# A change to a kernel

A Trainium2 kernel in raw Bass. Each change is traced through the code before it is run; then its result is given, and at the end why.

## The inputs

From the reference program:

~~~python
D_MODEL = 1024
BATCH = 1
SEQ = 256
DEPTH = 1
DEC_BATCH = 8
DEC_SEQ = 1
PAST_LEN = 2048
PAGE_SIZE = 128
BRANCH_W = D_MODEL // 2
SWA_HEAD_DIM = 64
SWA_HEADS = BRANCH_W // SWA_HEAD_DIM
SWA_KV_HEADS = 2
WINDOW = 128
SWA_BLOCK = 128
GDN_HEAD_DIM = 128
GDN_HEADS = BRANCH_W // GDN_HEAD_DIM
CONV_WIDTH = 4
GDN_CHUNK = 64
MEM_LEN = 256
MEM_HEADS = 4
MEM_HEAD_DIM = BRANCH_W // MEM_HEADS
N_BRANCH = 3
N_EXPERTS = 32
TOP_K = 4
D_FF = D_MODEL
SWIGLU_LIMIT = 7.0
SWIGLU_ALPHA = 1.702
MOE_BLOCK = 128
EPS = 1e-6
SWA_Q_W = SWA_HEADS * SWA_HEAD_DIM
SWA_KV_W = SWA_KV_HEADS * SWA_HEAD_DIM
GDN_W = GDN_HEADS * GDN_HEAD_DIM
GDN_CONV_W = 3 * GDN_W
MEM_W = MEM_HEADS * MEM_HEAD_DIM
GATE_W = N_BRANCH * D_MODEL
IN_SPLITS = (SWA_Q_W, SWA_KV_W, SWA_KV_W, GDN_W, GDN_W, GDN_W, GDN_W, GDN_HEADS, GDN_HEADS, MEM_W, GATE_W)
IN_WIDTH = sum(IN_SPLITS)
IN_OFFSETS = tuple(int(o) for o in np.cumsum(IN_SPLITS)[:-1])
kernel_name = 'hybrid_swa_gdn_mem_moe_step'
~~~

The reference program's inputs, by name, type and shape:

~~~text
x_prompt: float32 [1, 256, 1024]
x_sample: float32 [8, 1, 1024]
cache_swa_k: float32 [1, 8, 128, 2, 64]
cache_swa_v: float32 [1, 8, 128, 2, 64]
state_gdn: float32 [1, 8, 4, 128, 128]
state_conv: float32 [1, 8, 3, 1536]
cache_mem_k: float32 [1, 8, 256, 4, 128]
cache_mem_v: float32 [1, 8, 256, 4, 128]
mem_prompt: float32 [1, 256, 1024]
ln1_gain: float32 [1, 1024]
w_in: float32 [1, 1024, 6408]
q_norm_swa: float32 [1, 64]
k_norm_swa: float32 [1, 64]
swa_sinks: float32 [1, 8]
conv_w: float32 [1, 4, 1536]
a_log: float32 [1, 4]
dt_bias: float32 [1, 4]
gdn_norm: float32 [1, 128]
q_norm_mem: float32 [1, 128]
k_norm_mem: float32 [1, 128]
mem_norm: float32 [1, 1024]
w_mem_kv: float32 [1, 1024, 1024]
w_branch: float32 [1, 3, 512, 1024]
w_out: float32 [1, 1024, 1024]
ln2_gain: float32 [1, 1024]
w_router: float32 [1, 1024, 32]
b_router: float32 [1, 32]
w_mlp1: float32 [1, 32, 1024, 2048]
b_mlp1: float32 [1, 32, 2048]
w_mlp2: float32 [1, 32, 1024, 1024]
b_mlp2: float32 [1, 32, 1024]
~~~

## The kernel

This version passes the check below. Parts that the changes do not touch are left out, as marked.

~~~python
from contextlib import ExitStack
import concourse.bass as bass
from concourse import mybir
F32 = mybir.dt.float32
BF16 = mybir.dt.bfloat16
I32 = mybir.dt.int32
U32 = mybir.dt.uint32
ALU = mybir.AluOpType
ACT = mybir.ActivationFunctionType
AX = mybir.AxisListType.X
P = 128
D = 1024
# ... lines 13 to 62 left out
CHAINS = {
# ... lines 64 to 72 left out
    "pe_memory": [("ms_q_ps", 1), ("ms_qb", 8), ("ms_rows", 1), ("ms_pT_ps", 1), ("ms_o_ps", 8), ("ms_oT", 2)],
# ... lines 74 to 97 left out
def build_program(nc, ctx, A, O):
# ... lines 99 to 104 left out
    def sem(name):
        if name not in where:
            return handle(name)
        chain, i = where[name]
        signalled[name] = signalled.get(name, 0) + 1
        for before_it, count in CHAINS[chain][:i]:
            assert signalled.get(before_it, 0) == count, (name, before_it)
        assert signalled[name] <= CHAINS[chain][i][1], name
        return handle(chain)
# ... lines 114 to 125 left out
    arena = ctx.enter_context(nc.sbuf_tensor("arena", [P, ARENA], F32))
# ... lines 127 to 135 left out
    ident, ones, tri_strict = take(P), take(P), take(P)
# ... lines 137 to 191 left out
    B = [ctx.enter_context(nc.psum_tensor(f"bank{i}", [P, 512], F32)) for i in range(8)]
# ... lines 193 to 323 left out
    pick8 = grid(Kn_flat, P)
    q_nat8 = cols(Vm_flat, 0, 512)
# ... lines 326 to 375 left out
    def bc(v, n):
        return v.unsqueeze(len(v.shape)).broadcast_to([*v.shape, n])
# ... lines 378 to 454 left out
    def _(pool):
        def step(ins):
            link(pool, "pool_step", ins)
        step(pool.memset(arena[:, 0:3 * P], 1.0))
        step(pool.affine_select(out=ident, in_=ident, compare_op=ALU.is_equal, fill=0.0, base=0,
# ... lines 460 to 462 left out
        step(pool.affine_select(out=tri_incl, in_=tri_incl, compare_op=ALU.is_ge, fill=0.0, base=0,
                                pattern=[[1, P]], channel_multiplier=-1))
        step(pool.affine_select(out=tri_strict, in_=tri_strict, compare_op=ALU.is_gt, fill=0.0, base=0,
                                pattern=[[1, P]], channel_multiplier=-1))
        d16 = diag16.rearrange("p (a b) -> p a b", b=16)
        step(pool.affine_select(out=d16, in_=d16, compare_op=ALU.is_ge, fill=0.0, base=0,
                                pattern=[[-16, 8], [0, 16]], channel_multiplier=1))
        step(pool.affine_select(out=d16, in_=d16, compare_op=ALU.is_ge, fill=0.0, base=15,
                                pattern=[[16, 8], [0, 16]], channel_multiplier=-1))
        b64 = blk64.rearrange("p (a b) -> p a b", b=64)
        step(pool.affine_select(out=b64, in_=b64, compare_op=ALU.is_ge, fill=0.0, base=0,
                                pattern=[[-64, 2], [0, 64]], channel_multiplier=1))
# ... lines 475 to 479 left out
        step(pool.affine_select(out=neg_dist[:, 0:P], in_=neg_dist[:, 0:P], compare_op=ALU.is_ge, fill=NEG, base=0,
                                pattern=[[-1, P]], channel_multiplier=1))
        step(pool.affine_select(out=neg_dist[:, P:3 * P], in_=neg_dist[:, P:3 * P], compare_op=ALU.is_ge, fill=NEG,
                                base=P, pattern=[[-1, 2 * P]], channel_multiplier=1))
        step(pool.affine_select(out=neg_dist[:, P:3 * P], in_=neg_dist[:, P:3 * P], compare_op=ALU.is_ge, fill=NEG,
                                base=0, pattern=[[1, 2 * P]], channel_multiplier=-1))
# ... lines 486 to 542 left out
    def _(pe):
        def mm(out, lhsT, rhs, start=True, stop=True):
            return nc.tensor.matmul(out, lhsT, rhs, start=start, stop=stop, skip_group_check=True)
        def tr(out, in_):
            n = in_.shape[0]
            return nc.tensor.transpose(out, in_, ident[0:n, 0:n])
# ... lines 549 to 567 left out
        for c, (a, n) in enumerate(TOK):
            ins = mm(B[4][:, a:a + n], rs_col[0:n, c:c + 1].broadcast_to([n, P]), ident[0:n, 0:n])
        ins.then_inc(sem("rs_b"), 1)
        def turn_mem():
            pe.wait_ge(*at("mem_landed", 16))
            pe.wait_ge(*at("rsm_inv", 1))
            for c in range(2):
                ins = mm(B[4][:, P * c:P * c + P], rs_col[:, 3 + c:4 + c].broadcast_to([P, P]), ident)
# ... lines 576 to 594 left out
        def late(n, after=None, blocks=range(KD), scores=None):
# ... lines 596 to 751 left out
        late(14, after=10, blocks=range(0, 2))
# ... lines 753 to 774 left out
        late(16, after=14)
        pe.wait_ge(*at("ss_p", 1))
        mm(B[3][:, 0:64], ss_pb[0:64, :], ident[0:64, 0:64])
# ... lines 778 to 793 left out
        for c in range(2):
            for h in range(H_G):
                ins = mm(B[3 + c][:, P * h:P * h + P], beta_n[:, c, h:h + 1].broadcast_to([P, P]), ident)
# ... lines 797 to 828 left out
                for h in range(H_G):
                    m = 4 * c + h
                    out = bank[:, P * h:P * h + P]
                    ins = tr(out, inv[a][:, m, :]) if kind == "turn" else mm(out, inv[a][:, m, :], inv[b][:, m, :])
                ins.then_inc(sem("inv_ps"), 1)
            if s == 0:
                pe.wait_ge(*at("gd_kdec", 2))
                late(17)
            else:
                n, q = 18 + (s - 1) // 4, (s - 1) % 4
                late(n, after=n - 2 if n > 18 else None, blocks=range(2 * q, 2 * q + 2))
        for c in range(2):
            pe.wait_ge(*at(*inverse_out(len(INVERSE) - 1, c)))
        pe.wait_ge(*at("gd_vbeta", 2))
        def per_head(bank, left, right, name, **kw):
            for h in range(H_G):
                ins = mm(bank[:, P * h:P * h + P], left(h), right(h), **kw)
            if name:
                ins.then_inc(sem(name), 1)
        pe.wait_ge(*at("late_out", 23))
        T_inv = inv[3]
        per_head(B[1], lambda h: T_inv[:, h, :], lambda h: v_beta[:, h, :], "gd_v0")
        late(23, blocks=range(0, 2))
        pe.wait_ge(*at("gd_v0_evac", 1))
        per_head(B[2], lambda h: k_dec[:, h, :], lambda h: v_new[:, h, :], "gd_s1")
        per_head(B[3], lambda h: v_new[:, h, :], lambda h: intra[:, h, :], "gd_o0")
        late(23, blocks=range(2, 4))
        pe.wait_ge(*at("gd_s1_evac", 1))
        per_head(B[4], lambda h: cv[:, 4 + h, P:2 * P], lambda h: s_one[:, h, :], "gd_ks")
        late(23, blocks=range(4, 6))
        pe.wait_ge(*at("gd_r", 1))
        per_head(B[1], lambda h: T_inv[:, 4 + h, :], lambda h: r_new[:, h, :], "gd_v1")
        late(23, blocks=range(6, 8))
        pe.wait_ge(*at("gd_v1_evac", 1))
        for h in range(H_G):
            mm(B[5][:, P * h:P * h + P], s_one[:, h, :], q_dec[:, h, :], stop=False)
            ins = mm(B[5][:, P * h:P * h + P], v_new[:, h, :], intra[:, 4 + h, :], start=False)
        ins.then_inc(sem("gd_o1"), 1)
        per_head(B[2], lambda h: k_dec[:, 4 + h, :], lambda h: v_new[:, h, :], "gd_s2")
        stay_awake(B[0], 3, T)
        pe.wait_ge(*at("gdn_state_ready", 1))
        pe.wait_ge(*at("gs_kq", 1))
        for i in range(32):
            if i % 16 == 0:
                has_landed(pe, PC_STATE + i // 16)
            g, j = i % 4, i // 4
            ins = mm(B[j // 4][32 * g:32 * g + 32, P * (j % 4):P * (j % 4) + P], gs[:, 2 * i:2 * i + 32],
                     slot(PC_STATE + i // 16)[:, P * (i % 16):P * (i % 16) + P])
        ins.then_inc(sem("gs_ps"), 1)
        mm(B[2][:, 0:32], ones, gs_qk)
        mm(B[2][:, 32:96], ones[0:8, :], gs_dg[0:8, :]).then_inc(sem("gs_sums"), 1)
        late(24)
        pe.wait_ge(*at("gs_half_dve", 1))
        pe.wait_ge(*at("gs_half_act", 1))
        for j in range(8):
            ins = tr(B[5 + j // 4][:, P * (j % 4):P * (j % 4) + P], gs_by_row[:, P * j:P * j + P])
        ins.then_inc(sem("gs_back"), 1)
        late(25, after=24)
        pe.wait_ge(*at("gs_v", 1))
        tr(B[2][:, 0:P], vn_copies)
        tr(B[2][:, P:2 * P], k_copies).then_inc(sem("gs_rows"), 1)
        late(26, after=25)
        pe.wait_ge(*at("late_out", 24))
        for j in range(8):
            t, g = j // 4, j % 4
            if g == 0:
                pe.wait_ge(*at("gs_mask", t + 1))
            if j == 7:
                late(27, after=26, blocks=range(0, 4))
                pe.wait_ge(*at("gs_state_ready", 1))
            mm(B[OUTER_BANKS[j]][:, :], gs_nat[32 * g:32 * g + 32, P:2 * P],
               vn_mask[t][32 * g:32 * g + 32, :, :].rearrange("p a b -> p (a b)")).then_inc(sem("gs_outer"), 1)
        late(27, after=26, blocks=range(4, 8))
        pe.wait_ge(*at("gs_state_ready", 8))
        for h in range(H_M):
            ins = tr(B[0][0:NB, P * h:P * h + P], qm[:, h, 2 * P:T])
        ins.then_inc(sem("ms_q_ps"), 1)
        norm_sums(3, ones, sq3)
        pe.wait_ge(*at("hn_rt", 21))
        pe.wait_ge(*at("ms_q", 1))
# ... lines 909 to 915 stand in the diff
        pe.wait_ge(*at("late_out", 28))
        pe.wait_ge(*at("ms_s", 4))
        pe.wait_ge(*at("ms_s_act", 4))
        for c in range(2):
            ins = tr(B[0][0:32, P * c:P * c + P], ms_T[:, 32 * c:32 * c + 32])
        ins.then_inc(sem("ms_rows"), 1)
        branch(1, [2, 3])
        pe.wait_ge(*at("ms_p", 1))
        for c in range(2):
            ins = tr(B[1][:, 32 * c:32 * c + 32], ms[0:32, P * c:P * c + P])
        ins.then_inc(sem("ms_pT_ps"), 1)
        branch(1, [4])
        pe.wait_ge(*at("ms_pT", 1))
        for b in range(NB):
            i = PC_MV + b // 2
            has_landed(pe, i)
            v = grid(slot(i), 512)
            for c in range(2):
                ins = mm(B[2 + b // 4][32 * (b % 4):32 * (b % 4) + 32, :], ms_pT[:, 32 * c:32 * c + 32],
                         v[:, 2 * (b % 2) + c, :], start=(c == 0), stop=(c == 1))
            ins.then_inc(sem("ms_o_ps"), 1)
        branch(1, [5])
        for j in range(2):
            pe.wait_ge(*at("ms_o_evac", j + 1))
            for h in range(H_M):
                ins = tr(B[j][:, P * h:P * h + P], ms_pv[:, j, P * h:P * h + P])
            ins.then_inc(sem("ms_oT"), 1)
        branch(1, [6, 7])
        pe.wait_ge(*at("ms_done", 1))
        branch(2)
        def router_round(i):
            pe.wait_ge(*at("x1", 4 * i + 4))
            for k in range(4 * i, 4 * i + 4):
                g = 32 * (k % 4)
                ins = mm(B[5][g:g + 32, 0:T], w_rt[:, k, :], xT[:, k, :], start=(i == 0), stop=(i == 1))
            ins.then_inc(sem("lg_ps"), 1)
        def square_round(i):
            pe.wait_ge(*at("ln_sq", 4 * i + 6))
            for k in range(4 * i, 4 * i + 4):
                g = 32 * (k % 4)
                ins = mm(B[6][g:g + 32, 0:T], ones[:, 0:32], G[:, k, :], start=(i == 0), stop=(i == 1))
            ins.then_inc(sem("sq_ps"), 1)
        def rows_of_h2(c, j):
            a, n = TOK[c]
            pe.wait_ge(*at("gain_x", 4 * j + 4))
            for k in range(4):
                ins = tr(B[H2_BANKS[c][j]][0:n, P * k:P * k + P], hT[:, 4 * j + k, a:a + n])
            ins.then_inc(sem("h2_nat_ps"), 1)
        pe.wait_ge(*at("merged", 24))
        for d in range(8):
            i = PC_OUT + d // 2
            has_landed(pe, i)
            w = grid(slot(i), 256)
            if d >= 4:
                pe.wait_ge(*at("x1", d - 3))
            for k in range(KD):
                ins = mm(B[d % 4][:, 0:T], w[:, k, P * (d % 2):P * (d % 2) + P], mT[:, k, :], start=(k == 0), stop=(k == KD - 1))
            ins.then_inc(sem("out_ps"), 1)
        pe.wait_ge(*at("wrt_ready", 1))
        router_round(0)
        pe.wait_ge(*at("x1", 8))
        router_round(1)
        square_round(0)
        square_round(1)
        rows_of_h2(0, 0)
        rows_of_h2(0, 1)
        pe.wait_ge(*at("lgT", 1))
        pe.wait_ge(*at("sqT", 1))
        for c, (a, n) in enumerate(TOK):
            mm(B[4][0:n, 64 * c + 32:64 * c + 33], sqT[:, a:a + n], fold[:, 0:1])
            ins = mm(B[4][0:n, 64 * c:64 * c + 32], lgT[:, a:a + n], fold)
        ins.then_inc(sem("lg_nat"), 1)
        rows_of_h2(1, 0)
        rows_of_h2(1, 1)
        rows_of_h2(2, 0)
        rows_of_h2(2, 1)
        stay_awake(B[5], 2)
        pe.wait_ge(*at("sel", 1))
        for c, (a, n) in enumerate(TOK):
            for i in range(c):
# ... lines 996 to 1148 left out
        def turn_x(c, half):
            a, n = TOK[c]
            for i in range(4):
                mm(OB[half][c][0:n, P * i:P * i + P], xT[:, 4 * half + i, a:a + n], ident, start=(i == 0), stop=False)
# ... lines 1153 to 1178 left out
        def step(ins):
            link(act, "act_step", ins)
# ... lines 1181 to 1280 left out
        step(fn(gt1, gt1, ACT.Ln, bias=1.0))
# ... lines 1282 to 1491 left out
    def _(dve):
        v = nc.vector
        def step(ins):
            link(dve, "dve_step", ins)
# ... lines 1496 to 1533 left out
        for g in range(4):
            for t in range(2):
                a = 36 * g + 16 * t
                v.tensor_copy(own_item[32 * g:32 * g + 32, 4 * t:4 * t + 4], ident[32 * g:32 * g + 32, a:a + 4])
            v.tensor_copy(fold[32 * g:32 * g + 32, :], ident[32 * g:32 * g + 32, 32 * g:32 * g + 32])
# ... lines 1539 to 1549 left out
        v.tensor_tensor(w_rt, w_rt, bc(colp[:, LN2:LN2 + 8], 32), ALU.mult).then_inc(sem("wrt_ready"), 1)
# ... lines 1551 to 1556 left out
        step(v.tensor_tensor(kn8, kn8, bc(stat[:, 8:16], P), ALU.mult))
# ... lines 1558 to 1612 left out
        v.tensor_tensor(mm_s, mm_s, bc(stat[:, 16:24], NP_TOK), ALU.mult).then_inc(sem("mm_p"), 1)
# ... lines 1614 to 1641 left out
        v.tensor_tensor(sw_s3[:, :, 0:P], sw_s3[:, :, 0:P], bc(stat[:, 32:40], P), ALU.mult)
        v.tensor_tensor(sw_s3[:, :, P:3 * P], sw_s3[:, :, P:3 * P], bc(stat[:, 40:48], 2 * P),
# ... lines 1644 to 1654 left out
        v.tensor_tensor(ss_prod3, q_bd3, bc(qsk[:, 4, NP_TOK:T], 8), ALU.mult).then_inc(sem("ss_q"), 1)
# ... lines 1656 to 1674 left out
        step(v.tensor_tensor(ss_o3, grid(B[3][:, 0:64], 8), bc(vsT[:, NP_TOK:T], 8), ALU.mult))
# ... lines 1676 to 1712 left out
        for s, (kind, a, b, what) in enumerate(INVERSE):
            for c in range(1 if what[0] == "copy" else 2):
# ... lines 1715 to 1718 left out
                if what[0] == "parts":
# ... lines 1720 to 1722 left out
                    step(v.tensor_tensor(inv[3][:, g4, :], mid(ident, 4), inv[1][:, g4, :], ALU.subtract))
                    ins = v.tensor_tensor(inv[0][:, g4, :], inv[0][:, g4, :], mid(diag16, 4), ALU.mult)
                elif what[0] == "copy":
                    ins = v.tensor_copy(inv_flat[what[1]][:, own], ps)
                elif what[0] == "add":
                    ins = v.tensor_tensor(inv_flat[what[1]][:, own], inv_flat[what[1]][:, own], ps, ALU.add)
                else:
                    ins = v.tensor_tensor(inv_flat[what[1]][:, own], inv_flat[what[1]][:, own], ps, ALU.subtract)
                ins.then_inc(sem("inv"), 1)
        dve.wait_ge(*at("gd_s1", 1))
        v.tensor_copy(s_one.rearrange("p k n -> p (k n)"), B[2][:, :]).then_inc(sem("gd_s1_evac"), 1)
        dve.wait_ge(*at("gd_o0", 1))
        v.tensor_copy(oT[:, 4:8, 0:P], grid(B[3][:, :], P))
        dve.wait_ge(*at("gd_ks", 1))
        dve.wait_ge(*at("gd_vbeta", 2))
        for h in range(H_G):
            ins = v.scalar_tensor_tensor(r_new[:, h, :], B[4][:, P * h:P * h + P], g_sm[:, 44 + h:45 + h], v_beta[:, 4 + h, :],
                                         ALU.mult, ALU.add)
        ins.then_inc(sem("gd_r"), 1)
        dve.wait_ge(*at("gd_o1", 1))
        step(v.tensor_copy(oT[:, 4:8, P:2 * P], grid(B[5][:, :], P)))
        dve.wait_ge(*at("gd_s2", 1))
        for h in range(H_G):
            ins = v.scalar_tensor_tensor(s_one[:, h, :], s_one[:, h, :], g_sm[:, 28 + h:29 + h], B[2][:, P * h:P * h + P],
                                         ALU.mult, ALU.add)
        ins.then_inc(sem("gdn_state_ready"), 1)
        def by_bh(u):
            return u.rearrange("p h b -> p b h")
        kq4 = gs_kq.rearrange("p (b h) c -> p b h c", h=4)
        ks_, qs_ = cv[:, 4:8, NP_TOK:T], cv[:, 0:4, NP_TOK:T]
        bh = lambda u: u.rearrange("p (b h) -> p b h", h=4)
        dve.wait_ge(*at("gdn_state_ready", 1))
        v.tensor_copy(kq4[:, :, :, 0], by_bh(ks_))
        v.tensor_copy(kq4[:, :, :, 1], by_bh(qs_))
        v.tensor_tensor(bh(gs_qk), by_bh(ks_), by_bh(qs_), ALU.mult)
        dve.wait_ge(*at("gd_v1", 1))
        dg = gs_dg[0:8, :].rearrange("p (s b h) -> p s b h", s=2, h=4)
        v.tensor_tensor(dg[:, 0], bc(ident[0:8, 0:8], 4), mid(beta_n[0:8, 2, :], 8), ALU.mult)
        dve.wait_ge(*at("gs_eg", 1))
        v.tensor_tensor(dg[:, 1], bc(ident[0:8, 0:8], 4), mid(gt1[0:8, 2, :], 8), ALU.mult).then_inc(sem("gs_kq"), 1)
        dve.wait_ge(*at("gs_ps", 1))
        v.tensor_copy(gs_by_row[:, 0:512], B[0][:, :]).then_inc(sem("gs_half_dve"), 1)
        dve.wait_ge(*at("gs_sums", 1))
        step(v.tensor_copy(gs_bc, B[2][:, 0:96]))
        dve.wait_ge(*at("gs_back", 1))
        for j in range(2):
            ins = v.tensor_copy(gs_sq[:, 16 * j:16 * j + 16, :].rearrange("p (j g) c -> p j g c", g=4),
                                B[5 + j][:, :].rearrange("p (j g x) -> p j g x", g=4, x=32)[:, :, :, 0:2])
        step(ins)
        sq = gs_sq
        step(v.tensor_tensor(gs_t, sq[:, :, 0], gs_bc[:, 64:96], ALU.mult))
        step(v.tensor_tensor(bh(gs_t), by_bh(cv[:, 8:12, NP_TOK:T]), bh(gs_t), ALU.subtract))
        step(v.tensor_tensor(gs_vn, gs_t, gs_bc[:, 32:64], ALU.mult))
        step(v.tensor_tensor(gs_bc[:, 0:32], gs_bc[:, 0:32], gs_vn, ALU.mult))
        step(v.tensor_tensor(gs_qk, sq[:, :, 1], gs_bc[:, 64:96], ALU.mult))
        v.tensor_tensor(by_bh(oT[:, 4:8, NP_TOK:T]), bh(gs_qk), bh(gs_bc[:, 0:32]), ALU.add)
        v.tensor_copy(grid(vn_copies, 32), mid(gs_vn, 4))
        v.tensor_copy(grid(k_copies, 32), gs_kq[:, :, 0].unsqueeze(1).broadcast_to([P, 4, 32])).then_inc(sem("gs_v"), 1)
        for j in range(2):
            i = PC_STATE + j
            has_landed(dve, i)
            v.tensor_tensor(s_out3[:, 16 * j:16 * j + 16, :], grid(slot(i), P), bc(gs_bc[:, 64 + 16 * j:80 + 16 * j], P),
                            ALU.mult).then_inc(sem("state_used"), 1)
        dve.wait_ge(*at("gs_rows", 1))
        step(v.tensor_copy(gs_nat, B[2][:, 0:2 * P]))
        for t in range(2):
            v.tensor_tensor(vn_mask[t], mid(gs_nat[:, 0:P], 4), bc(own_item[:, 4 * t:4 * t + 4], P),
                            ALU.mult).then_inc(sem("gs_mask"), 1)
        for j in range(8):
            dve.wait_ge(*at("gs_outer", j + 1))
            dst = s_out[:, 512 * j:512 * j + 512]
            v.tensor_tensor(dst, dst, B[OUTER_BANKS[j]][:, :], ALU.add).then_inc(sem("gs_state_ready"), 1)
        def merge(j, chunks=range(8)):
            n = BRANCHES[j]
            for d in chunks:
                dve.wait_ge(*at("branch", 8 * j + d + 1))
                ps = B[4 + d % 4][:, 0:T]
                if j == 0:
                    v.tensor_tensor(mT[:, d, :], ps, gates[:, 8 * n + d, :], ALU.mult).then_inc(sem("merged"), 1)
                else:
# ... lines 1803 to 1809 stand in the diff
        for b in range(NB):
            i = PC_MK + b // 2
            has_landed(dve, i)
            dve.wait_ge(*at("ms_qb", b + 1))
            if b >= 3 and b % 2:
                dve.wait_ge(*at("ms_s_act", b // 2))
            kb = grid(slot(i)[:, 1024 * (b % 2):1024 * (b % 2) + 1024], 512)
            prod = mk_prod[b % 2]
            v.tensor_tensor(prod.rearrange("p (c h) d -> p c (h d)", c=2), kb, mid(B[1 + b % 2][:, :], 2),
                            ALU.mult).then_inc(sem("ms_mul"), 1)
            if b % 2 == 0:
                dve.wait_ge(*at("ms_mul", b + 1))
                v.reduce_sum(ms_T4[:, :, b, :], prod.rearrange("p (c h) d -> p c h d", c=2), AX).then_inc(sem("ms_s"), 1)
            if b == 0:
                dve.wait_ge(*at("gates", 1))
            merge(0, [b])
            if b % 2 == 0:
                dve.wait_ge(*at("ms_s", b // 2 + 1))
            if b == 3:
                norm_scale(3, lambda i: oT[:, 4 + i, :], lambda i: column(C_GDN))
                dve.wait_ge(*at("hn_done", 21))
                v.tensor_tensor(oT_flat[:, 4 * T:8 * T], oT_flat[:, 4 * T:8 * T], zT_flat, ALU.mult).then_inc(sem("o_ready"), 1)
        dve.wait_ge(*at("ms_rows", 1))
        step(v.tensor_copy(ms[0:32, :], B[0][0:32, 0:256]))
        step(v.tensor_reduce(stat[0:32, 0:1], ms[0:32, :], AX, ALU.max))
        v.tensor_scalar(stat[0:32, 1:2], stat[0:32, 0:1], -(HD_M ** -0.5), None, ALU.mult).then_inc(sem("ms_m"), 1)
        dve.wait_ge(*at("gates", 2))
        merge(1, [0])
        dve.wait_ge(*at("ms_e", 1))
        step(v.reciprocal(stat[0:32, 2:3], stat[0:32, 2:3]))
        v.tensor_scalar(ms[0:32, :], ms[0:32, :], stat[0:32, 2:3], None, ALU.mult).then_inc(sem("ms_p"), 1)
        merge(1, [1])
        dve.wait_ge(*at("ms_pT_ps", 1))
        v.tensor_copy(ms_pT, B[1][:, 0:64]).then_inc(sem("ms_pT"), 1)
        merge(1, [2, 3, 4])
        for j in range(2):
            dve.wait_ge(*at("ms_oT", j + 1))
            for h in range(H_M):
                a = P * h + 16 * j + h
                ins = v.tensor_copy(oT[:, 8 + h, NP_TOK + 4 * j:NP_TOK + 4 * j + 4], B[j][:, a:a + 109:36])
        ins.then_inc(sem("ms_done"), 1)
        merge(1, range(5, 8))
        dve.wait_ge(*at("gates", 3))
        merge(2)
        for d in range(8):
            dve.wait_ge(*at("out_ps", d + 1))
            v.tensor_tensor(xT[:, d, :], xT[:, d, :], B[d % 4][:, 0:T], ALU.add).then_inc(sem("x1"), 1)
        step(v.memset(lg_n, 0.0))
        v.memset(top_flat, 0.0)
        step(v.memset(top_i, 0))
        dve.wait_ge(*at("gdn_stored", 1))
        dve.wait_ge(*at("sq_ps", 2))
        v.tensor_copy(sqT, B[6][:, 0:T]).then_inc(sem("sqT"), 1)
        dve.wait_ge(*at("rs_root", 1))
        v.reciprocal(rs_n[:, 0:2], rs_n[:, 0:2])
        v.reciprocal(rs_n[0:NB, 2:3], rs_n[0:NB, 2:3]).then_inc(sem("rs_ready"), 1)
        dve.wait_ge(*at("rs_ready", 1))
        for c, (a, n) in enumerate(TOK):
            ins = v.scalar_tensor_tensor(lg_n[0:n, c, :], B[4][0:n, 64 * c:64 * c + 32], rs_n[0:n, c:c + 1], brow_b[0:n, :],
                                         ALU.mult, ALU.add)
        step(ins)
        for c, (a, n) in enumerate(TOK):
            ins = v.max(top_v[0:n, c, :], lg_n[0:n, c, :])
        step(ins)
        for c, (a, n) in enumerate(TOK):
            v.max_index(top_i[0:n, c, :], top_v[0:n, c, :], lg_n[0:n, c, :])
        v.tensor_tensor(top_p, top_v[:, :, 0:4], top_v[:, :, 0:1].broadcast_to([P, 3, 4]), ALU.subtract).then_inc(sem("top"), 1)
        dve.wait_ge(*at("top", 1))
        step(v.tensor_copy(top_f, top_i))
        step(v.tensor_tensor(hot4, iota32.unsqueeze(1).unsqueeze(1).broadcast_to([P, 3, 4, 32]), bc(top_f[:, :, 0:4], 32), ALU.is_equal))
        v.tensor_reduce(sel_n, hot4.rearrange("p c k e -> p c e k"), AX, ALU.add).then_inc(sem("sel"), 1)
        dve.wait_ge(*at("top_e", 1))
        dve.wait_ge(*at("moe_ready", 1))
        step(v.tensor_reduce(top_s, top_p, AX, ALU.add))
        step(v.reciprocal(top_s, top_s))
        step(v.tensor_tensor(top_p, top_p, bc(top_s, 4), ALU.mult))
        step(v.tensor_tensor(hot4, hot4, bc(top_p, 32), ALU.mult))
        v.tensor_reduce(gate_n, hot4.rearrange("p c k e -> p c e k"), AX, ALU.add).then_inc(sem("gate_ready"), 1)
        dve.wait_ge(*at("rank", 1))
        v.scalar_tensor_tensor(pos_n[:, 0:2, :], grid(B[5][:, 0:64], 32), 1.0, sel_n[:, 0:2, :], ALU.add, ALU.mult)
# ... lines 1890 to 1925 left out
        def activate(pair, u, half, b1):
# ... lines 1927 to 1930 left out
            v.tensor_tensor(grid(t, BLK), grid(B[2 + half][:, :], BLK), bc(own, BLK), ALU.add).then_inc(sem("e_step"), 1)
# ... lines 1932 to 2027 left out
~~~

## The check

Each version is built for the chip and then run in the instruction-level simulator with its race detector on. The run must end, and the outputs must be finite and agree with the reference within bounds. A version can fail by a data race, a semaphore race, a deadlock, NaN or inf, wrong values, a read of memory that it has not written, or a refusal by the build. The simulator fills memory that was never written with NaN and refuses most reads of bytes that still belong to an earlier tile. The race detector takes semaphore waits and drains, with what follows from them, as order. Queue order serves between TensorE's matmuls and transposes, except in the row-tile case below; on another engine it does not order a compute instruction's write after an earlier compute instruction's read, whatever the distance. It also counts as data races, when nothing orders them, two engines on one PSUM bank and 32-partition quadrant, reads included; two matmuls from different row tiles of one tiling mode into one bank and quadrant; and two Pool instructions in which different Q7 cores both read or both write the same 16 partitions, the cores being counted from each operand's start partition. A wait on an engine's compute instruction covers its earlier compute instructions. Most reads of SBUF or PSUM bytes last written under another tensor's name are refused, padding included.

## Change 1, to the kernel above

~~~diff
--- before.py
+++ after.py
@@ -909,7 +909,7 @@
         for b in range(NB):
             if b >= 2:
                 pe.wait_ge(*at("ms_mul", b - 1))
-            mm(B[1 + b % 2][:, :], pick8[0:8, b, :], q_nat8[0:8, :]).then_inc(sem("ms_qb"), 1)
+            mm(B[1 + b % 2][:, :], pick8[:, b, :], q_nat8).then_inc(sem("ms_qb"), 1)
             branch(0, [b])
         pe.wait_ge(*at("o_ready", 1))
         branch(1, [0, 1])
@@ -1803,7 +1803,8 @@
                     step(v.tensor_tensor(mtmp[:, d % 2, :], ps, gates[:, 8 * n + d, :], ALU.mult))
                     v.tensor_tensor(mT[:, d, :], mT[:, d, :], mtmp[:, d % 2, :], ALU.add).then_inc(sem("merged"), 1)
         dve.wait_ge(*at("gd_s2", 1))
-        v.tensor_copy(pick8[0:8, :, :], bc(ident[0:8, 0:8], P))
+        v.memset(q_nat8, 0.0)
+        v.tensor_copy(pick8, bc(ident[:, 0:8], P))
         dve.wait_ge(*at("ms_q_ps", 1))
         v.tensor_copy(q_nat8[0:8, :], B[0][0:8, :]).then_inc(sem("ms_q"), 1)
         ms_T4 = ms_T.rearrange("p (c b h) -> p c b h", c=2, h=4)
~~~

### Trace

1. Hunk 1 (PE, loop over `b`): the `ms_qb` matmul takes `pick8[:, b, :]` and `q_nat8` on all 128 partitions instead of 0:8. The output stays `B[1 + b % 2]`, and the increments are unchanged. Hunk 2 (DVE, after `merge` is defined): a new `v.memset(q_nat8, 0.0)`, no increment; `pick8` is filled on 128 partitions from `ident[:, 0:8]`; the copy `v.tensor_copy(q_nat8[0:8, :], B[0][0:8, :])` stays, signalling `ms_q`. Buffers are `Kn_flat` (pick8) and columns 0:512 of `Vm_flat` (q_nat8). No name is new.

2. Shapes and legality. `pick8[:, b, :]` is [128, 128] stationary, `q_nat8` is [128, 512] moving, and the output is 512 fp32 columns, one 2 KiB bank. `ident[:, 0:8]` is [128, 8], and `bc(..., P)` makes it [128, 8, 128], matching `pick8 = grid(Kn_flat, P)` with NB = 8 blocks. The memset is an SBUF write on DVE. Nothing here gives the build a reason to refuse.

3. Values. `pick8[p, b, m]` = 1 if p == b, else 0. For b = 0 row 0 is ones; for b = 3 row 3; for b = 7 row 7; rows 8..127 are zero in every block. If `q_nat8` holds queries in rows 0..7 and zeros in 8..127, the sum over 128 rows is row b of the queries broadcast to 128 outputs, the same as with K = 8. Could a NaN in rows 8..127 meet a zero weight? The memset writes all 128 rows of the 512 columns, so not if it lands as intended.

4. Does PE see both operands complete? PE has `pe.wait_ge(*at("ms_q", 1))` before the loop. The increment sits on the DVE copy into `q_nat8[0:8, :]`, and a wait on a compute instruction covers its engine's earlier compute instructions, so the memset and the `pick8` copy are covered as well. Write-to-read across engines is closed.

5. Older users of the bytes. DVE reaches this place after `dve.wait_ge(*at("gs_outer", j + 1))` for j = 7, and then `dve.wait_ge(*at("gd_s2", 1))`. Every PE read up to the eighth outer product is therefore finished, the `k_dec` and `v_new` matmuls included. The memset now precedes `dve.wait_ge(*at("ms_q_ps", 1))`, though, whereas the old write to `Vm_flat` followed it. What PE reads in between is `qm[:, h, 2 * P:T]`, `ident` and the operands of `late(27)`. Where `qm` and `Vm_flat` lie is in left-out lines, so that stays undecided and carries no weight.

6. Neighbours on DVE. In order the queue holds: memset of `q_nat8` rows 0..127; copy into `pick8`; wait `ms_q_ps` >= 1; copy into `q_nat8[0:8, :]`. The first and last write the same bytes, partitions 0..7, 512 fp32 each. Is the second write ordered after the first? The memset has no `then_inc` and is not wrapped in `step`; the `pick8` copy has none either, so no later increment covering the memset is waited on before the last copy.

7. Can the `ms_q_ps` wait close it indirectly? That increment is on PE's transposes of `qm` into `B[0]`. The last DVE signal PE waits for before them is `gs_state_ready` at 8, put on the last `s_out` add, which precedes the memset in the DVE queue. So PE's signal says nothing of the memset: it can even have fired before the memset is issued. No drain stands between.

8. Is queue order enough on DVE? The check grants queue order only among TensorE instructions; waits and drains are what count elsewhere. The Trainium skill's Vector engine page also warns that the per-op pipeline flush is not a data-visibility fence, measured there for read-after-write. The passing code treats the same pattern as needing order: `step(v.memset(lg_n, 0.0))` stands before the partial-row write into `lg_n`, and `v.memset(top_flat, 0.0)` is followed by `step(v.memset(top_i, 0))`, whose wait covers it. The new memset has no such cover. The two overlapping writes stay unordered on every schedule.

9. Remaining places. `pick8` has one write and one PE reader phase, covered by step 4. `B[1]` and `B[2]` reuse keeps its `ms_mul` waits. Semaphore counts are untouched, so no deadlock or chain assertion arises.

10. Weighing: values, shapes and counts hold. What remains is the write-after-write between the memset and the copy on rows 0..7 of `q_nat8`, with no wait on DVE's own progress between. The forecast is a data race reported at that pair; a possible overlap of `Vm_flat` with a late reader ranks below it.

Verdict before the run: it fails with a data race (chance of passing: 10 in 100).

### Result

The version failed with a data race.

~~~text
RaceCondition: Single-core race (core 0)
WRITE(arena) without proper synchronization with prior op WRITE(arena) which is DVE instruction #368, but this WRITE is only synchronized with DVE instructions through #367.
Prior Instruction I-4618 : DVE Memset wait:S[pe_delta]>=62 out=[dt.float32@arena_set+20142:[[28632, 128], [1, 512]]] mode=Const constant=0 
Current Instruction I-4621 : DVE TensorCopy wait:S[pe_memory]>=1 out=[dt.float32@arena_set+20142:[[28632, 8], [1, 512]]] in=[dt.float32@bank0_set:[[512, 8], [1, 512]]]  update:S[dve_memory]++1
~~~

## Trying a fix

Steps 6 to 8 found it: #368 (I-4618) is `v.memset(q_nat8, 0.0)`, and I-4621, the copy into `q_nat8[0:8, :]`, waits only for `pe_memory` >= 1, which is `ms_q_ps`; DVE order ends at #367. The repair must order the memset's completion before that copy.

~~~diff
--- before.py
+++ after.py
@@ -1804,5 +1804,5 @@
                     v.tensor_tensor(mT[:, d, :], mT[:, d, :], mtmp[:, d % 2, :], ALU.add).then_inc(sem("merged"), 1)
         dve.wait_ge(*at("gd_s2", 1))
-        v.memset(q_nat8, 0.0)
+        step(v.memset(q_nat8, 0.0))
         v.tensor_copy(pick8, bc(ident[:, 0:8], P))
         dve.wait_ge(*at("ms_q_ps", 1))
~~~

With `step` the memset signals its completion and DVE waits for it, as at `step(v.memset(lg_n, 0.0))`, so the copy is ordered after it. The 128-row operands stay. The added wait needs only DVE's own memset, so a deadlock is unlikely, and no named count moves. What remains is an older tenant of `Vm_flat` or `Kn_flat` in left-out lines, but the run got past the memset and reported only this pair. A pass is likely. Chance of passing: 89 in 100.

The patched version passed the check.

The run confirms that the order supplied by `step` is enough, though it was not run on a chip. The forecast's "DVE waits for it" reads the left-out body of `link`; the pass agrees. The patch cures the fault and keeps both 128-row operands. The printed lines show no second place to mend.

## Why change 1 failed

The check's rule decides the case: waits and drains order two writes on DVE, and DVE queue order does not. Before the change no memset of these bytes stood between the last `s_out` add and the copy, so the copy had no such write to wait for.

Harm on a chip is not settled. The Trainium skill's Vector engine page denies that the DRAIN makes a same-engine read-after-write safe, but reports that one intervening op removed the stale read, and here the `pick8` copy intervenes. That measurement is not of two overlapping writes.

The trace in hindsight. The forecast of a data race was right, and steps 6, 7 and 8 decided it. Step 5 left open where `qm` and `Vm_flat` lie, since those lines are left out; the patched version keeps the early memset and passes, so the check finds no race there. Step 8 reads `step(v.memset(top_i, 0))` as a covering wait although the body of `link` is left out; the pass of the patched version agrees with that reading. The same pass agrees with the shapes and the zero-row sum of steps 2 and 3.

To carry over. When a write is added before another write of overlapping bytes on the same compute engine, TensorE aside, look for a wait or a drain that orders the first write before the second, and trace any cross-engine wait between them back to the last instruction of that engine that it really covers.
